# A change to a kernel

A Trainium2 kernel in raw Bass. Each change is traced through the code before it is run; then its result is given, and at the end why.

## The inputs

From the reference program:

~~~python
D_MODEL = 2048
BATCH = 1
SEQ = 512
DEPTH = 1
DEC_BATCH = 8
DEC_SEQ = 4
PAST_LEN = 2048
PAGE_SIZE = 128
N_HEADS = 8
N_KV_HEADS = 4
Q_PER_KV = N_HEADS // N_KV_HEADS
HEAD_DIM = 64
ROT_DIM = HEAD_DIM // 4
ROPE_THETA = 500000.0
Q_BLOCK = 128
ATT_WIDTH = N_HEADS * 2 * HEAD_DIM
KV_WIDTH = N_KV_HEADS * 2 * HEAD_DIM
LRU_WIDTH = 1024
LRU_BLOCKS = 8
LRU_BLOCK_W = LRU_WIDTH // LRU_BLOCKS
CONV_W = 4
LRU_C = 8.0
N_KEYS = 128
N_EXPERTS = N_KEYS * N_KEYS
PEER_HEADS = 8
PEER_TOPK = 16
PEER_KEY_DIM = 256
PEER_HALF = PEER_KEY_DIM // 2
PEER_POS_BLOCK = 128
RMS_EPS = 1e-6
OFF_Q = ATT_WIDTH
OFF_K = OFF_Q + KV_WIDTH
OFF_V = OFF_K + KV_WIDTH
OFF_L = OFF_V + LRU_WIDTH
OFF_GA = OFF_L + D_MODEL
IN_WIDTH = OFF_GA + D_MODEL
kernel_name = 'hybrid_diffattn_rglru_peer_step'
F32 = jnp.float32
~~~

The reference program's inputs, by name, type and shape:

~~~text
x_prompt: float32 [1, 512, 2048]
x_sample: float32 [8, 4, 2048]
cache_k: float32 [1, 160, 128, 4, 128]
cache_v: float32 [1, 160, 128, 4, 128]
state_conv: float32 [1, 8, 3, 1024]
state_h: float32 [1, 8, 1024]
page_table: int32 [8, 16]
norm1_g: float32 [1, 2048]
w_in: float32 [1, 2048, 7168]
lambda_q1: float32 [1, 64]
lambda_k1: float32 [1, 64]
lambda_q2: float32 [1, 64]
lambda_k2: float32 [1, 64]
subln_g: float32 [1, 128]
conv_w: float32 [1, 4, 1024]
conv_b: float32 [1, 1024]
lru_wa: float32 [1, 8, 128, 128]
lru_ba: float32 [1, 1024]
lru_wx: float32 [1, 8, 128, 128]
lru_bx: float32 [1, 1024]
lru_lambda: float32 [1, 1024]
w_att_up: float32 [1, 1024, 2048]
w_lru_up: float32 [1, 1024, 2048]
w_out: float32 [1, 2048, 2048]
norm2_g: float32 [1, 2048]
peer_wq: float32 [1, 2048, 2048]
peer_k1: float32 [1, 128, 128]
peer_k2: float32 [1, 128, 128]
peer_u: float32 [1, 16384, 2048]
peer_v: float32 [1, 16384, 2048]
final_g: float32 [2048]
~~~

## The kernel

This version passes the check below. Parts that the changes do not touch are left out, as marked.

~~~python
from contextlib import ExitStack, contextmanager
import numpy as np
import concourse.bass as bass
from concourse import mybir
F32 = mybir.dt.float32
I32 = mybir.dt.int32
U32 = mybir.dt.uint32
ALU = mybir.AluOpType
ACT = mybir.ActivationFunctionType
AX = mybir.AxisListType
P = 128
D = 2048
DC = D // P
SEQ, NB, NT = 512, 8, 4
TB = SEQ // P
# ... lines 16 to 18 left out
NH, NG, HD = 8, 4, 64
# ... lines 20 to 23 left out
NK, PH, TOPK = 128, 8, 16
SLOTS = PH * TOPK
HF = P // 2
EPS = 1e-6
LAM_INIT = 0.8 - 0.6 * float(np.exp(-0.3 * 0))
HC = 256
COL_Q, COL_K, COL_V, COL_L, COL_GA, COL_GL = 0, 1024, 1536, 2048, 3072, 5120
NEG = -1e30
C_ID, C_CAUSAL, C_NEW, C_COMB, C_CS, C_ISC, C_REP, C_IOTA, C_ONE, C_PAGE, C_SEL, C_TOK = (
# ... lines 33 to 39 left out
    bb, g, comp, r, t = p // 64, p // 16 % 4, p // 8 % 2, p // 4 % 2, p % 4
    key = np.arange(NS)
    for pair in range(NB // 2):
        seen = (key[None, :] // NT == (2 * pair + bb)[:, None]) & (key[None, :] % NT <= t[:, None])
# ... lines 44 to 46 left out
    for tb in range(TB + 1):
# ... lines 48 to 60 left out
class Steps:
    def __init__(self, eng, sem):
        self.eng, self.sem, self.n = eng, sem, 0
    def did(self, ins):
        ins.then_inc(self.sem, 1)
        self.n += 1
# ... lines 67 to 72 stand in the diff
NB0 = [0, 2]
RING, RING2 = 6, 5
# ... lines 75 to 79 left out
def build_trunk(nc, io):
    with ExitStack() as ctx:
        def sem(name):
            return ctx.enter_context(nc.semaphore(name))
        AREA = 53100
        area = ctx.enter_context(nc.sbuf_tensor("area", [P, AREA], F32))
        PS = ctx.enter_context(nc.psum_tensor("PS", [P, 8, 512], F32))
        def at(off, words, spec=None, **dims):
            assert off + words <= AREA
            v = area[:, off:off + words]
            return v.rearrange(spec, **dims) if spec else v
        RING_AT, XN_AT, H0_AT, E0_AT = 0, 12288, 16384, 20480
        W_AT, X1_AT, L_AT, F_AT = 21312, 29504, 34112, 36416
# ... lines 93 to 95 left out
        Xn = [at(XN_AT + s * D, D) for s in range(2)]
        h0 = at(H0_AT, 2 * D, "p (b n) -> p b n", b=2)
        h1 = at(X1_AT, 3 * D, "p (b n) -> p b n", b=3)
        eid0 = at(E0_AT, 256).bitcast(I32)
        gate0 = at(E0_AT + 256, 256)
# ... lines 101 to 110 left out
        ident, causal = const[:, C_ID:C_ID + P], const[:, C_CAUSAL:C_CAUSAL + P]
# ... lines 112 to 117 left out
        gT = small(33)
        ssq = small(5)
        rstd = small(5)
# ... lines 121 to 125 left out
        stats = small(64)
# ... lines 127 to 129 left out
        eps = small(1)
# ... lines 131 to 138 stand in the diff
        def store(eng, dst, src):
# ... lines 140 to 146 left out
        xp = io["x_prompt"][0].rearrange("(b p) d -> b p d", p=P)
        xsm = io["x_sample"].rearrange("b t d -> (b t) d")
        NCH = D // HC
# ... lines 150 to 158 left out
        s_row = [sem(f"row_slot{s}_in") for s in range(RING)]
        s_used = sem("rows_used")
        s_gelu = sem("gelu")
        eid1 = at(44608, GN[1]).bitcast(I32)
# ... lines 163 to 169 stand in the diff
            earlier = [e for e in range(c) if SLOT[e] == SLOT[c]]
# ... lines 171 to 174 left out
        def slot_col(tile0, tile1, tb, j):
            tile, first = (tile0, tb * P) if tb < 2 else (tile1, (tb - 2) * P)
            return tile[:, first + j:first + j + 1]
        def fetch_rows(g_, upto):
            for c in range(fetched[0], min(upto, N_COLS)):
                table, tb, j = COLS[c]
                if LAST[c] is not None:
                    g_.wait_ge(s_used, LAST[c] + 1)
                if tb >= 2 and table == 0 and j % 16 == 0:
                    g_.wait_ge(s_route, (0, PH, 2 * PH)[tb - 2] + j // 16 + 1)
                g_.indirect_dma_start(ring[SLOT[c]], None, io[("peer_u", "peer_v")[table]][0],
# ... lines 186 to 191 stand in the diff
                row, act = ring[SLOT[c]], slot_col(acts0, acts1, tb, j)
# ... lines 193 to 204 left out
        def act_cols(tile0, tile1, tb):
            n = P if tb < TB else NS
            tile, first = (tile0, tb * P) if tb < 2 else (tile1, (tb - 2) * P)
# ... lines 208 to 219 left out
        xs = at(0, 5 * D, "p (b n) -> p b n", b=5)
        junk = at(F_AT, 2 * D, "p (b n) -> p b n", b=2)
# ... lines 222 to 230 left out
        s_x = [sem(f"x_in{tb}") for tb in range(5)]
        s_sq, s_ms, s_root = sem("squares"), sem("mean_squares"), sem("root")
        s_xs, s_tr, s_ev_a, s_ev_v = sem("x_scaled"), sem("x_transposed"), sem("evac_scalar"), sem("evac_vector")
        s_gT, s_gTe, s_pT, s_pTe = sem("gains_tr"), sem("gains_ready"), sem("prm_tr"), sem("prm_ready")
        s_lamw, s_lame = sem("lam_parts"), sem("lam_exp")
# ... lines 236 to 242 stand in the diff
                    act.wait_ge(s_ones, 1)
                for i, tb in enumerate(tbs):
                    if k == 0:
                        act.wait_ge(s_x[tb], 16)
                    if i >= 2:
                        act.wait_ge(s_sq, before + i - 1)
                    act.activation(junk2[:rows(tb), i % 2, :], src(tb), ACT.Square,
                                   accum_out=ssq[:rows(tb), tb:tb + 1]).then_inc(s_sq, 1)
# ... lines 251 to 269 left out
            def scale_block(v, tb, out):
                v.tensor_scalar(out, src(tb), rstd[:rows(tb), tb:tb + 1], None, ALU.mult).then_inc(s_xs, 1)
            def evac_vector(v, i, tb):
                for q in (1, 3):
# ... lines 274 to 278 left out
                    ins.then_inc(s_ev_v, 1)
            def turn(pe, i, tb, block):
# ... lines 281 to 287 stand in the diff
                                           ident[:rows(tb), :rows(tb)])
                    ins.then_inc(s_tr, 1)
            return squares, evac_scalar, scale, scale_block, evac_vector, turn
        def xnT_part(tb, d):
# ... lines 292 to 303 stand in the diff
                        sp_.dma_start(gains[16:32, :], io["norm2_g"][0].rearrange("(k p) -> k p", p=P)).then_inc(s_prm, 16)
# ... lines 305 to 310 stand in the diff
                act.dma_start(prm[24:32, :], io["state_h"][0]).then_inc(s_prm, 16)
# ... lines 312 to 314 left out
                for r, name in enumerate(("lambda_q1", "lambda_k1", "lambda_q2", "lambda_k2")):
                    act.dma_start(lamq[:, r, :], io[name][0].partition_broadcast(P)).then_inc(s_lamq, 16)
# ... lines 317 to 322 left out
            def _(v):
                v.memset(ssq, 1.0).then_inc(s_ones, 1)
                scale(v)
                v.wait_ge(s_lamq, 64)
                for a in range(2):
# ... lines 328 to 342 stand in the diff
                pe.wait_ge(s_const, 16)
                pe.wait_ge(s_prm, 16 * 10)
                pe.transpose(PS[:, 7, 0:33], gains[0:33, :], ident[0:33, 0:33]).then_inc(s_gT, 1)
# ... lines 346 to 353 stand in the diff
        s_ab, s_tm, s_sr, s_lru = sem("a_and_tanh"), sem("one_minus_a2"), sem("root_u"), sem("lru_block")
# ... lines 355 to 358 left out
        s_S, s_nb, s_p, s_dg = sem("scores"), sem("neg_max"), sem("exp"), sem("diagonals")
# ... lines 360 to 371 left out
# ... lines 372 to 378 stand in the diff
# ... lines 379 to 437 left out
# ... lines 438 to 446 stand in the diff
# ... lines 447 to 452 left out
                    for c in range(2, 8):
# ... lines 454 to 456 left out
                        for m, name in enumerate(("lru_wa", "lru_wx")):
# ... lines 458 to 463 stand in the diff
# ... lines 464 to 466 left out
                        for d in range(DC):
# ... lines 468 to 473 stand in the diff
                        for i, tb in enumerate(tbs):
# ... lines 475 to 489 left out
                def _(act):
                    if g == 0:
                        act.wait_ge(s_spl[0], 1)
                        act.activation(sp[:, 1, :], sp[:, 0, :], ACT.Exp, scale=-1.0).then_inc(s_spl[1], 1)
                    for n in range(LB):
                        act.wait_ge(s_xl, 8 * g + n + 1)
                        ins = act.activation(xlP[:, n, 3:3 + PN], PS[:, n % 4, 0:PN], ACT.Copy)
# ... lines 497 to 502 stand in the diff
# ... lines 503 to 505 left out
                            act.activation(dst, PS[:rows(tb), 4 + k % 2, 0:HC], ACT.Copy).then_inc(s_qkve, 1)
# ... lines 507 to 512 left out
                        act.activation(th[:, 0:n_], rg[:, a, 0:n_], ACT.Tanh, scale=-1.0).then_inc(s_ab, 1)
                        act.wait_ge(s_tm, 8 * g + c + 1)
                        act.activation(uu[:, 0:n_], th[:, 0:n_], ACT.Sqrt).then_inc(s_sr, 1)
# ... lines 516 to 522 stand in the diff
# ... lines 523 to 587 left out
                    if g == 0:
# ... lines 589 to 594 stand in the diff
        lastrows = at(W_AT + 4128, LW)
        def stage2(g, columns):
            tbs, nb, r0 = TBS[g], NBG[g], NB0[g]
            kp = io["k_prompt"][0, 0].rearrange("(b p) g c -> b p (g c)", p=P)
# ... lines 599 to 605 stand in the diff
# ... lines 606 to 609 left out
                    for i, tb in enumerate(tbs):
# ... lines 611 to 622 left out
                        v.tensor_tensor(t2, tmp[:, 2], tmp[:, 3], ALU.add).then_inc(s_rope, 1)
# ... lines 624 to 626 left out
# ... lines 627 to 634 stand in the diff
# ... lines 635 to 650 left out
                def _(act):
                    for i, tb in enumerate(tbs):
                        for q in range(3):
                            n = 3 * i + q
                            dst = (qT[g][:, 4 * q:4 * q + 4, i * P:i * P + rows(tb)] if q < 2
                                   else kT[:, :, tb * P:tb * P + rows(tb)])
                            act.wait_ge(s_qkt, 3 * r0 + n + 1)
                            act.activation(dst, PS[:, n % 4, :].rearrange("p (j t) -> p j t", j=4)[:, :, 0:rows(tb)],
                                           ACT.Copy).then_inc(s_qke, 1)
                @block.sync
                def _(sp_):
# ... lines 662 to 666 left out
                    if g:
# ... lines 668 to 670 left out
# ... lines 671 to 676 stand in the diff
# ... lines 677 to 687 left out
        PAIRS = NB // 2
# ... lines 689 to 694 left out
        def load_cache(g_, i):
            pr, what, bb, hf = i // 8, i // 4 % 2, i // 2 % 2, i % 2
# ... lines 697 to 700 left out
        def stage3(g, columns):
            its = [(h, qb) for h in range(NH) for qb in TBS[g][:2]]
# ... lines 703 to 714 stand in the diff
                        h, qb = its[it]
                        if it >= 3:
                            pe.wait_ge(s_p, b0 + it - 2)
                        for c in range(2):
                            ins = pe.matmul(PS[:, c + 2 * (it % 3), 0:(qb + 1) * P], qT[g][64 * c:64 * c + 64, h, q_cols(qb)],
                                            kT[64 * c:64 * c + 64, h // 2, 0:(qb + 1) * P], start=True, stop=True)
                        ins.then_inc(s_S, 1)
# ... lines 722 to 790 left out
                def _(act):
# ... lines 792 to 813 left out
                    if g:
                        act.wait_ge(s_qbd, 1)
                        for c in range(2):
                            for gg in range(NG):
                                for r in range(2):
                                    col = 16 * gg + 8 * c + 4 * r
                                    act.activation(
                                        qbd[64 * c:64 * c + 64, :, gg, col:col + 4],
# ... lines 822 to 835 stand in the diff
                            if jwhat == 0:
                                g_.wait_ge(s_T, 32 * jp + 8 * (jn + 1))
                            else:
                                g_.wait_ge(s_v, 4 * jp + jn + 1)
                        load_cache(g_, i)
                        ahead = base + per * pr + keys_cols * min(i % 8 + 1, 6) // 6
# ... lines 842 to 847 stand in the diff
                        bb, u = n // 16, n % 16
# ... lines 849 to 942 left out
                def _(v):
                    for pr in range(PAIRS):
# ... lines 945 to 954 left out
                        v.wait_ge(s_ps, pr + 1)
                        steps_v.did(v.tensor_tensor(sst[:, 6:7], sst[:, 4:5], sst[:, 5:6], ALU.add))
                        steps_v.settle()
                        steps_v.did(v.reciprocal(sst[:, 7:8], sst[:, 6:7]))
                        steps_v.settle()
# ... lines 960 to 965 stand in the diff
# ... lines 966 to 968 left out
# ... lines 969 to 975 stand in the diff
# ... lines 976 to 987 left out
# ... lines 988 to 995 stand in the diff
# ... lines 996 to 1020 left out
                def _(act):
                    act.wait_ge(s_ams, g + 1)
                    act.activation(ars, ars, ACT.Sqrt).then_inc(s_art, 1)
                    if g:
                        gelu(act, 0)
                    for i in range(NCH):
                        for part, dst, tile_done, s in ((0, sga, s_ga, s_sga), (1, sgl, s_gl, s_sgl)):
                            for x in range(2):
                                act.wait_ge(tile_done, 16 * g + 2 * i + x + 1)
                                act.activation(dst[:, 2 * (i % 2) + x, 0:n_], PS[:, 4 * part + 2 * (i % 2) + x, 0:n_],
                                               ACT.Sigmoid).then_inc(s, 1)
                @block.vector
                def _(v):
# ... lines 1034 to 1037 left out
                    v.tensor_scalar(ars.rearrange("p (k t) -> p k t", k=8), PS[:, :, 0:n_],
                                    1.0 / P, EPS, ALU.mult, ALU.add).then_inc(s_ams, 1)
                    v.wait_ge(s_art, g + 1)
                    steps_v.did(v.reciprocal(ars, ars))
# ... lines 1042 to 1047 stand in the diff
                        use_some(v, columns)
                        for x in range(2):
# ... lines 1050 to 1052 left out
                            v.tensor_tensor(dst, sga[:, b, 0:n_], PS[:, b, 0:n_], ALU.mult).then_inc(s_mA, 1)
# ... lines 1054 to 1063 stand in the diff
                        sp_.dma_start(h[:rows(tb), i, :], xp[tb] if tb < TB else xsm).then_inc(s_xr, 16)
                    for c in range(2, NCH):
                        sp_.wait_ge(s_o, o0 + nb * (c - 1))
                        load_w(sp_, c % 2, w_out[:, :, HC * c:HC * (c + 1)])
                    for a in range(2):
                        sp_.wait_ge(s_o, o0 + nb * (NCH - 1 + a))
# ... lines 1070 to 1077 stand in the diff
                        wait_w(pe, c % 2)
                        for i, tb in enumerate(tbs):
                            k = c * nb + i
                            if k >= 8:
                                pe.wait_ge(s_hadd, o0 + k - 7)
                            for d in range(DC):
                                ins = pe.matmul(PS[:rows(tb), k % 8, 0:HC], mT[g][:, d, i * P:i * P + rows(tb)], W[:, c % 2, d, :],
                                                start=d == 0, stop=d == DC - 1)
                            ins.then_inc(s_o, 1)
                @block.scalar
                def _(act):
                    if g:
                        gelu(act, 1)
                @block.vector
                def _(v):
                    if g:
                        coefs(v, 1)
                    v.wait_ge(s_xr, 16 * (NB0[g] + nb))
                    for c in range(NCH):
                        use_some(v, columns)
                        for i, tb in enumerate(tbs):
                            k = c * nb + i
# ... lines 1100 to 1105 stand in the diff
        gfb = at(41024, D)
        xn2T = mT
        def stage7(g, columns):
# ... lines 1109 to 1118 stand in the diff
                        sp_.dma_start(kk[:, a, :], io[f"peer_k{a + 1}"][0]).then_inc(s_kk, 16)
                @block.scalar
                def _(act):
                    squares(act)
                    act.wait_ge(s_kkt, g + 1)
                    act.activation(kkT, PS[:, 4, 0:2 * NK].rearrange("p (a n) -> p a n", a=2), ACT.Copy).then_inc(s_kke, 1)
# ... lines 1125 to 1132 stand in the diff
                    for i in range(2):
                        scale_block(v, tbs[i], xsc[:, i, :])
                    for i, tb in enumerate(tbs):
                        evac_vector(v, i, tb)
                        if i + 2 < len(tbs):
                            v.wait_ge(s_tr, seen + 4 * (i + 1))
                            scale_block(v, tbs[i + 2], xsc[:rows(tbs[i + 2]), i % 2, :])
                    use_some(v, columns)
                @block.tensor
                def _(pe):
                    pe.wait_ge(s_kk, 32 * (g + 1))
                    for a in range(2):
                        ins = pe.transpose(PS[:, 4, a * NK:(a + 1) * NK], kk[:, a, :], ident)
# ... lines 1146 to 1153 stand in the diff
                at_[0] += words
                return at(at_[0] - words, words, spec, **dims)
# ... lines 1156 to 1163 left out
            best = room(16 * nb, "p (b k) -> p b k", b=nb)
            sel = room(16 * nb, "p (b k) -> p b k", b=nb).bitcast(U32)
# ... lines 1166 to 1183 stand in the diff
                    for a in range(2):
                        sp_.wait_ge(s_qp, 2 * (PH - 1 + a))
                        load_w(sp_, a, w_in[:, :, COL_L + HC * a:COL_L + HC * (a + 1)])
                @block.tensor
                def _(pe):
# ... lines 1189 to 1197 left out
                    def scores(c):
                        pe.wait_ge(s_qpe, 2 * c + 2)
                        if c >= 2:
                            pe.wait_ge(s_l1, c - 1)
                        for i, tb in enumerate(tbs):
                            for u in range(2):
# ... lines 1204 to 1229 stand in the diff
                            did(v.max(vals[:, i, u, 0:8], ks[i][:, u]))
# ... lines 1231 to 1257 left out
                        for i in range(nb):
                            did(v.max(best[:, i, 8:16], cand2[:, i]))
# ... lines 1260 to 1266 stand in the diff
                        did(v.tensor_scalar(selp[:, 1, :], flat, 15, None, ALU.bitwise_and))
# ... lines 1268 to 1274 left out
                        for u in range(2):
# ... lines 1276 to 1280 left out
                            did(v.tensor_tensor(picked.rearrange("p (b k) i -> p b k i", b=nb),
                                                eq.rearrange("p (b k) i -> p b k i", b=nb),
                                                idxf[:, :, u, :].unsqueeze(2).broadcast_to([P, nb, 16, 16]), ALU.mult))
                            settle()
# ... lines 1285 to 1305 stand in the diff
        lists = at(35648, 3 * 256, "p (a t) -> p a t", a=3)
# ... lines 1307 to 1339 left out
        def stage9():
# ... lines 1341 to 1353 left out
            def root(act, n):
# ... lines 1355 to 1367 left out
                act.activation(junk2[0:np_], src, ACT.Square, accum_out=fsq[0:np_, tb:tb + 1]).then_inc(s_ysq, 1)
# ... lines 1369 to 1375 stand in the diff
                        sp_.dma_start(vrows[n % 3], io["peer_v"][0][NK * n:NK * (n + 1), :]).then_inc(s_vin[n % 3], 16)
                    sp_.dma_start(gfb, io["norm2_g"][0].partition_broadcast(P)).then_inc(s_g2, 16)
# ... lines 1378 to 1402 left out
                def _(g_):
                    fetch_rows(g_, N_COLS)
# ... lines 1405 to 1555 left out
                def _(v):
# ... lines 1557 to 1737 left out
                    for n in range(4):
# ... lines 1739 to 1756 stand in the diff
        'peer_k2', 'peer_u', 'peer_v', 'final_g']
_OUTS = {'y_prompt': (1, SEQ, D), 'y_sample': (NB, NT, D), 'k_prompt': (1, 1, SEQ, NG, P), 'v_prompt': (1, 1, SEQ, NG, P),
         'conv_prompt': (1, 1, CW - 1, LW), 'h_prompt': (1, 1, LW), 'k_sample': (1, NB, NT, NG, P),
         'v_sample': (1, NB, NT, NG, P), 'conv_sample': (1, NB, CW - 1, LW), 'h_sample': (1, NB, LW)}
def kernel(**inputs):
# ... lines 1762 to 1764 left out
    arrays, io = {}, {}
    for name in _INS + ['const']:
        a = np.ascontiguousarray(inputs[name]) if name != 'const' else shape_constants()
        arrays[f"in_{name}_dram"] = a
        io[name] = nc.dram_tensor(f"in_{name}_dram", a.shape, mybir.dt.from_np(a.dtype), kind="ExternalInput").ap()
    for name, shape in _OUTS.items():
        io[name] = nc.dram_tensor(f"out_{name}_dram", shape, F32, kind="ExternalOutput").ap()
# ... lines 1772 to 1774 left out
~~~

## The check

Each version is built for the chip and then run in the instruction-level simulator with its race detector on. The run must end, and the outputs must be finite and agree with the reference within bounds. A version can fail by a data race, a semaphore race, a deadlock, NaN or inf, wrong values, a read of memory that it has not written, or a refusal by the build. The simulator fills memory that was never written with NaN and refuses most reads of bytes that still belong to an earlier tile.

## Change 1, to the kernel above

~~~diff
--- before.py
+++ after.py
@@ -67,6 +67,23 @@
         return ins
     def settle(self):
         self.eng.wait_ge(self.sem, self.n)
+class Part:
+    def __init__(self):
+        self.programs = {}
+    def __enter__(self):
+        return self
+    def __exit__(self, *_):
+        return None
+    def sync(self, f):
+        self.programs["sync"] = f
+    def gpsimd(self, f):
+        self.programs["gpsimd"] = f
+    def tensor(self, f):
+        self.programs["tensor"] = f
+    def scalar(self, f):
+        self.programs["scalar"] = f
+    def vector(self, f):
+        self.programs["vector"] = f
 TBS = [[0, 1], [2, 3, 4]]
 GN = [256, 256 + NS]
 NBG = [2, 3]
@@ -131,8 +148,33 @@
         g08 = small(1)
         def rows(tb):
             return P if tb < TB else NS
-        def block_():
-            return nc.Block(no_gpsimd_drain=True)
+        def run(*parts):
+            with nc.Block(no_gpsimd_drain=True) as block:
+                @block.sync
+                def _(sp_):
+                    for p in parts:
+                        if "sync" in p.programs:
+                            p.programs["sync"](sp_)
+                @block.gpsimd
+                def _(g_):
+                    for p in parts:
+                        if "gpsimd" in p.programs:
+                            p.programs["gpsimd"](g_)
+                @block.tensor
+                def _(pe):
+                    for p in parts:
+                        if "tensor" in p.programs:
+                            p.programs["tensor"](pe)
+                @block.scalar
+                def _(act):
+                    for p in parts:
+                        if "scalar" in p.programs:
+                            p.programs["scalar"](act)
+                @block.vector
+                def _(v):
+                    for p in parts:
+                        if "vector" in p.programs:
+                            p.programs["vector"](v)
         steps_v = Steps(nc.vector, sem("vector_steps"))
         out_done = sem("out_done")
         outs = [0]
@@ -163,7 +205,7 @@
         gate1 = at(44608 + GN[1], GN[1])
         acts1 = at(44608 + 2 * GN[1], GN[1])
         s_route = sem("late_heads_routed")
-        fetched, used = [0], [0]
+        fetched, used, planned = [0], [0], [0]
         SLOT = [c % RING if c < RING_END else (c - RING_END) % RING2 for c in range(N_COLS)]
         NTH, LAST = [], []
         for c in range(N_COLS):
@@ -186,6 +228,10 @@
                                       bass.IndirectOffsetOnAxis(ap=slot_col(eid0, eid1, tb, j), axis=0)
                                       ).then_inc(s_row[SLOT[c]], 16)
                 fetched[0] = c + 1
+        def fetch_for(g_, columns):
+            planned[0] += columns
+            if columns:
+                fetch_rows(g_, planned[0] + RING)
         def use_rows(v, upto):
             for c in range(used[0], upto):
                 table, tb, j = COLS[c]
@@ -236,7 +282,8 @@
         s_spl = [sem(f"softplus_{k}") for k in range(2)]
         s_ones = sem("ssq_set")
         def transposed_norm(k, tbs, src, dst, gcol, junk2):
-            before = (0, 5, 7)[k]
+            before = (0, 2, 4, 7)[k]
+            first = (0, 2, None, 4)[k]
             nb, lo = len(tbs), tbs[0]
             def squares(act):
                 if k == 0:
@@ -281,7 +328,7 @@
                 pe.wait_ge(s_xs, before + i + 1)
                 for q in range(4):
                     if i:
-                        pe.wait_ge((s_ev_a, s_ev_v)[q % 2], 2 * (before + i - 1) + q // 2 + 1)
+                        pe.wait_ge((s_ev_a, s_ev_v)[q % 2], 2 * (first + i - 1) + q // 2 + 1)
                     for j in range(4):
                         d = 4 * q + j
                         ins = pe.transpose(PS[:, q, j * P:j * P + rows(tb)], block[:, d * P:(d + 1) * P],
@@ -292,12 +339,13 @@
             g, first = (0, tb * P) if tb < 2 else (1, (tb - 2) * P)
             return xnT[g][:, d, first:first + rows(tb)]
         squares, evac_scalar, scale, scale_block, evac_vector, turn = transposed_norm(
-            0, [0, 1, 2, 3, 4], lambda tb: xs[:rows(tb), tb, :], xnT_part, 0, junk)
-        with block_() as block:
+            0, [0, 1], lambda tb: xs[:rows(tb), tb, :], xnT_part, 0, junk)
+        stage0 = Part()
+        with stage0 as block:
             @block.sync
             def _(sp_):
-                for tb in range(5):
-                    sp_.dma_start(xs[:rows(tb), tb, :], xp[tb] if tb < TB else xsm).then_inc(s_x[tb], 16)
+                for tb in range(2):
+                    sp_.dma_start(xs[:, tb, :], xp[tb]).then_inc(s_x[tb], 16)
                     if tb == 0:
                         sp_.dma_start(const, io["const"]).then_inc(s_const, 16)
                         sp_.dma_start(gains[0:16, :], io["norm1_g"][0].rearrange("(k p) -> k p", p=P)).then_inc(s_prm, 16)
@@ -305,6 +353,8 @@
                         sp_.dma_start(gains[32:33, :], io["subln_g"]).then_inc(s_prm, 16)
                 for a in range(2):
                     load_w(sp_, a, w_in[:, :, COL_L + HC * a:COL_L + HC * (a + 1)])
+                for tb in range(2, 5):
+                    sp_.dma_start(xs[:rows(tb), tb, :], xp[tb] if tb < TB else xsm).then_inc(s_x[tb], 16)
             @block.scalar
             def _(act):
                 act.dma_start(prm[0:24, :], io["state_conv"][0].rearrange("b j c -> (b j) c")).then_inc(s_prm, 16)
@@ -328,15 +378,15 @@
                     ins = v.tensor_tensor_reduce(lamp[:, a, :], lamq[:, 2 * a, :], lamq[:, 2 * a + 1, :], 1.0, 0.0,
                                                  ALU.mult, ALU.add, stats[:, a:a + 1])
                 ins.then_inc(s_lamw, 1)
-                for tb in range(5):
-                    scale_block(v, tb, xs[:rows(tb), tb, :])
+                for tb in range(2):
+                    scale_block(v, tb, xs[:, tb, :])
                 v.wait_ge(s_gT, 1)
                 v.tensor_copy(gT, PS[:, 7, 0:33]).then_inc(s_gTe, 1)
                 v.wait_ge(s_pT, 1)
                 v.tensor_copy(prmT, PS[:, 6, 0:320].rearrange("p (n c) -> p n c", n=LB)).then_inc(s_pTe, 1)
                 v.wait_ge(s_gTe, 1)
                 v.wait_ge(s_pTe, 1)
-                for tb in range(5):
+                for tb in range(2):
                     evac_vector(v, tb, tb)
             @block.tensor
             def _(pe):
@@ -346,8 +396,8 @@
                 for n in range(LB):
                     ins = pe.transpose(PS[:, 6, 40 * n:40 * n + 40], prm[0:40, n * P:(n + 1) * P], ident[0:40, 0:40])
                 ins.then_inc(s_pT, 1)
-                for tb in range(5):
-                    turn(pe, tb, tb, xs[:rows(tb), tb, :])
+                for tb in range(2):
+                    turn(pe, tb, tb, xs[:, tb, :])
         s_xl, s_xle, s_pad = sem("xl_tile"), sem("xl_evac"), sem("conv_rows")
         s_wab = [sem(f"lru_w{a}_in") for a in range(2)]
         s_xc, s_gate, s_sig, s_la = sem("xc_ready"), sem("gates_psum"), sem("gates"), sem("log_a")
@@ -372,7 +422,8 @@
         s_kk, s_kkt, s_kke = sem("peer_keys_in"), sem("peer_keys_T"), sem("peer_keys_sbuf")
         s_qp, s_qpe = sem("query_tile"), sem("query_evac")
         s_ks, s_l1, s_rel, s_gexp = sem("key_scores"), sem("key_scores_read"), sem("gate_logits"), sem("gate_exp")
-        s_g2 = sem("norm2_gain_in")
+        s_g2, s_routed = sem("norm2_gain_in"), sem("routed")
+        s_ev_x, s_rx = sem("evac_late_x"), sem("late_x_rstd")
         s_gf, s_eps, s_ysq, s_root2, s_y, s_sum = (sem("final_gain_in"), sem("eps_set"), sem("y_squares"),
                                                   sem("y_root"), sem("y_ready"), sem("samples_summed"))
         qk = at(F_AT, 3 * 1536, "p (b n) -> p b n", b=3)
@@ -438,9 +489,11 @@
         def stage1(g, columns):
             n_, tbs, nb, q0 = GN[g], TBS[g], NBG[g], 8 * NB0[g]
             PN = 256
-            with block_() as block:
+            with Part() as block:
                 @block.sync
                 def _(sp_):
+                    if g:
+                        sp_.wait_ge(s_ks, PH)
                     for n in range(2):
                         for m, name in enumerate(("lru_wa", "lru_wx")):
                             sp_.dma_start(wab[:, n, m, :], io[name][0, n]).then_inc(s_wab[n], 16)
@@ -458,6 +511,8 @@
                             sp_.dma_start(wab[:, c % 2, m, :], io[name][0, c]).then_inc(s_wab[c % 2], 16)
                 @block.tensor
                 def _(pe):
+                    if g:
+                        pe.wait_ge(s_ev_x, 4 * nb)
                     for n in range(LB):
                         c, j = n // 2, n % 2
                         if j == 0:
@@ -468,6 +523,8 @@
                             ins = pe.matmul(PS[:, n % 4, 0:n_], W[:, c % 2, d, j * P:(j + 1) * P], xnT[g][:, d, :],
                                             start=d == 0, stop=d == DC - 1)
                         ins.then_inc(s_xl, 1)
+                    if g:
+                        pe.wait_ge(s_l1, PH)
                     for c in range(8):
                         a = c % 2
                         wait_w(pe, a)
@@ -497,6 +554,9 @@
                         if g:
                             ins = act.activation(xlS[:, n, :, 3:7], b_t(PS[:, n % 4, PN:n_]), ACT.Copy)
                         ins.then_inc(s_xle, 1)
+                    if g:
+                        act.wait_ge(s_rel, 1)
+                        act.activation(gate0, gate0, ACT.Exp).then_inc(s_gexp, 1)
                     for c in range(8):
                         a = c % 2
                         for i, tb in enumerate(tbs):
@@ -516,7 +576,9 @@
                 @block.gpsimd
                 def _(g_):
                     if columns:
-                        fetch_rows(g_, used[0] + sum(columns) + RING)
+                        g_.wait_ge(s_routed, 1)
+                        g_.wait_ge(s_tr, 4 * (4 + NBG[1]))
+                        fetch_for(g_, sum(columns))
                 @block.vector
                 def _(v):
                     if g == 0:
@@ -589,6 +651,7 @@
                         steps_v.did(v.tensor_copy(carry[:, :, 0:3], xlP[:, :, PN:PN + 3]))
                         steps_v.did(v.tensor_copy(carry[:, :, 3:4], lruT[0][:, :, PN - 1:PN]))
                         steps_v.settle()
+            return block
         qT = [at(W_AT, NH * GN[g], "p (h t) -> p h t", h=NH) for g in range(2)]
         rtmp = at(W_AT + 2304, 2 * 4 * 192, "p (b a g e) -> p b a g e", b=2, a=4, g=24)
         last = at(W_AT + 3840, LB * 36, "p (n c) -> p n c", n=LB)
@@ -599,7 +662,7 @@
             vp = io["v_prompt"][0, 0].rearrange("(b p) g c -> b p (g c)", p=P)
             ks = io["k_sample"][0].rearrange("b t g c -> (b t) (g c)")
             vs = io["v_sample"][0].rearrange("b t g c -> (b t) (g c)")
-            with block_() as block:
+            with Part() as block:
                 @block.vector
                 def _(v):
                     if g:
@@ -627,8 +690,7 @@
                     use_some(v, columns)
                 @block.gpsimd
                 def _(g_):
-                    if columns:
-                        fetch_rows(g_, used[0] + RING)
+                    fetch_for(g_, columns)
                 @block.tensor
                 def _(pe):
                     if g:
@@ -671,6 +733,7 @@
                         store(sp_, io["conv_prompt"][0, 0], lastrows[32:35, :])
                         store(sp_, io["h_prompt"][0], lastrows[35:36, :])
                     sp_.wait_ge(out_done, 16 * outs[0])
+            return block
         pb = at(F_AT, 2 * 2 * SEQ, "p (b c k) -> p b c k", b=2, c=2)
         wTb = at(F_AT + 2048, 2 * SEQ, "p (b k) -> p b k", b=2)
         dg = at(F_AT + 3072, 2 * 2 * P, "p (b c k) -> p b c k", b=2, c=2)
@@ -703,12 +766,12 @@
             b0 = 16 * g
             def q_cols(qb):
                 return slice((qb % 2) * P, (qb % 2 + 1) * P)
-            with block_() as block:
+            with Part() as block:
                 @block.gpsimd
                 def _(g_):
                     if g:
                         load_cache(g_, 0)
-                        fetch_rows(g_, used[0] + columns * len(its) + RING)
+                        fetch_for(g_, columns * len(its))
                 @block.tensor
                 def _(pe):
                     def scores(it):
@@ -822,14 +885,15 @@
                                         qT[1][64 * c:64 * c + 64, 2 * gg + r, 256:288].rearrange("p (b t) -> p b t", b=NB),
                                         ACT.Copy)
                         act.activation(kTn, kT[:, :, SEQ:T], ACT.Copy)
+            return block
         def stage4(keys_cols, values_cols):
-            base = used[0]
             per = keys_cols + values_cols
-            with block_() as block:
+            with Part() as block:
                 @block.gpsimd
                 def _(g_):
+                    base = planned[0]
                     for i in range(1, 32):
-                        pr, what, bb, hf = i // 8, i // 4 % 2, i // 2 % 2, i % 2
+                        pr = i // 8
                         if i >= 3:
                             j = i - 3
                             jp, jwhat, jn = j // 8, j // 4 % 2, j % 4
@@ -842,6 +906,7 @@
                         if i % 8 >= 6:
                             ahead += values_cols * (i % 8 - 5) // 2
                         fetch_rows(g_, ahead + RING)
+                    planned[0] += PAIRS * per
                 @block.tensor
                 def _(pe):
                     def turn_keys(pr, n):
@@ -960,6 +1025,7 @@
                         v.tensor_scalar(comb, const[:, C_COMB:C_COMB + 64], sst[:, 7:8], csel, ALU.mult,
                                         ALU.mult).then_inc(s_c64, 1)
                         use_some(v, values_cols)
+            return block
         sga = at(41024, 4 * 288, "p (x t) -> p x t", x=4)
         sgl = at(42176, 4 * 288, "p (x t) -> p x t", x=4)
         def stage5(g, columns):
@@ -969,7 +1035,7 @@
             def load_up(sp_, i):
                 sp_.dma_start(up[:, 0:AC, :], w_att_up[:, :, HC * i:HC * (i + 1)]).then_inc(s_w2, 16)
                 sp_.dma_start(up[:, AC:DC, :], w_lru_up[:, :, HC * i:HC * (i + 1)]).then_inc(s_w2, 16)
-            with block_() as block:
+            with Part() as block:
                 @block.sync
                 def _(sp_):
                     for i in range(NCH):
@@ -988,8 +1054,7 @@
                     load_w(sp_, 1, w_out[:, :, HC:2 * HC])
                 @block.gpsimd
                 def _(g_):
-                    if columns:
-                        fetch_rows(g_, used[0] + columns * NCH + RING)
+                    fetch_for(g_, columns * NCH)
                 @block.tensor
                 def _(pe):
                     pe.wait_ge(s_asq, g + 1)
@@ -1042,6 +1107,14 @@
                     steps_v.settle()
                     v.scalar_tensor_tensor(af, af, g08, ars, ALU.mult, ALU.mult).then_inc(s_attn, 1)
                     if g:
+                        v.wait_ge(s_gexp, 1)
+                        gates, sums = gate0.rearrange("p (h k) -> p h k", k=16), stats[:, 16:32]
+                        steps_v.did(v.tensor_reduce(sums, gates, AX.X, ALU.add))
+                        steps_v.settle()
+                        steps_v.did(v.reciprocal(sums, sums))
+                        steps_v.settle()
+                        steps_v.did(v.tensor_tensor(gates, gates, sums.unsqueeze(2).broadcast_to([P, 16, 16]), ALU.mult))
+                        steps_v.settle()
                         coefs(v, 0)
                     v.wait_ge(s_attn, g + 1)
                     for i in range(NCH):
@@ -1054,10 +1127,11 @@
                             steps_v.did(v.tensor_tensor(sgl[:, b, 0:n_], sgl[:, b, 0:n_], PS[:, 4 + b, 0:n_], ALU.mult))
                             steps_v.settle()
                             v.tensor_tensor(dst, dst, sgl[:, b, 0:n_], ALU.add).then_inc(s_mB, 1)
+            return block
         def stage6(g, columns):
             tbs, nb, o0 = TBS[g], NBG[g], 8 * NB0[g]
             h = (h0, h1)[g]
-            with block_() as block:
+            with Part() as block:
                 @block.sync
                 def _(sp_):
                     for i, tb in enumerate(tbs):
@@ -1070,8 +1144,7 @@
                         load_w(sp_, a, w_q[:, :, HC * a:HC * (a + 1)])
                 @block.gpsimd
                 def _(g_):
-                    if columns:
-                        fetch_rows(g_, used[0] + columns * NCH + RING)
+                    fetch_for(g_, columns * NCH)
                 @block.tensor
                 def _(pe):
                     for c in range(NCH):
@@ -1100,6 +1173,7 @@
                             v.wait_ge(s_o, o0 + k + 1)
                             dst = h[:rows(tb), i, HC * c:HC * (c + 1)]
                             v.tensor_tensor(dst, dst, PS[:rows(tb), k % 8, 0:HC], ALU.add).then_inc(s_hadd, 1)
+            return block
         kkT = at(46368, 2 * NK, "p (a n) -> p a n", a=2)
         kk = at(46112, 2 * P, "p (a n) -> p a n", a=2)
         xsc = at(41024, 2 * D, "p (b n) -> p b n", b=2)
@@ -1109,10 +1183,10 @@
             tbs = TBS[g]
             h = (h0, h1)[g]
             squares, evac_scalar, scale, scale_block, evac_vector, turn = transposed_norm(
-                1 + g, tbs, lambda tb: h[:rows(tb), tb - tbs[0], :],
+                1 + 2 * g, tbs, lambda tb: h[:rows(tb), tb - tbs[0], :],
                 lambda tb, d: xn2T[g][:, d, (tb - tbs[0]) * P:(tb - tbs[0]) * P + rows(tb)], 16, xsc)
-            seen = 4 * (5 + NB0[g])
-            with block_() as block:
+            seen = 4 * (2, 7)[g]
+            with Part() as block:
                 @block.sync
                 def _(sp_):
                     for a in range(2):
@@ -1125,8 +1199,7 @@
                     evac_scalar(act)
                 @block.gpsimd
                 def _(g_):
-                    if columns:
-                        fetch_rows(g_, used[0] + columns + RING)
+                    fetch_for(g_, columns)
                 @block.vector
                 def _(v):
                     scale(v)
@@ -1146,8 +1219,13 @@
                     ins.then_inc(s_kkt, 1)
                     for i, tb in enumerate(tbs):
                         turn(pe, i, tb, xsc[:rows(tb), i % 2, :])
+            return block
         SUMS = 8 * 16 + 8
+        gfb0 = at(L_AT, D)
+        junk3 = at(10240, D)
         def stage8():
+            late = TBS[1]
+            before = 4
             tbs, nb, n_ = TBS[0], NBG[0], GN[0]
             at_ = [0]
             def room(words, spec=None, **dims):
@@ -1166,18 +1244,15 @@
             selp = room(32 * nb, "p (a m) -> p a m", a=2).bitcast(U32)
             selpf = room(32 * nb, "p (a m) -> p a m", a=2)
             pick = room(32 * nb, "p (a m) -> p a m", a=2)
-            rel = room(16 * nb, "p (b k) -> p b k", b=nb)
-            gexp = room(16 * nb, "p (b k) -> p b k", b=nb)
-            gsum = room(nb)
-            assert at_[0] <= 12288
+            assert at_[0] <= 4096
             qc = at(43072, 2 * 2 * n_, "p (a u t) -> p a u t", a=2, u=2)
             def key_scores(c, i, u=slice(0, 2)):
                 bank = 4 + 2 * (c % 2) + i // 2
                 return PS[:, bank, (i % 2) * 2 * NK:(i % 2 + 1) * 2 * NK].rearrange("p (u n) -> p u n", u=2)[:, u]
-            with block_() as block:
+            with Part() as block:
                 @block.sync
                 def _(sp_):
-                    sp_.dma_start(gfb, io["norm2_g"][0].partition_broadcast(P)).then_inc(s_g2, 16)
+                    sp_.dma_start(gfb0, io["norm2_g"][0].partition_broadcast(P)).then_inc(s_g2, 16)
                     for c in range(2, PH):
                         sp_.wait_ge(s_qp, 2 * (c - 1))
                         load_w(sp_, c % 2, w_q[:, :, HC * c:HC * (c + 1)])
@@ -1204,26 +1279,77 @@
                                 ins = pe.matmul(key_scores(c, i, u)[0:rows(tb)], qc[:, c % 2, u, i * P:i * P + rows(tb)],
                                                 kkT[:, u, :], start=True, stop=True)
                         ins.then_inc(s_ks, 1)
+                    def turn_late(i):
+                        tb = late[i]
+                        pe.wait_ge(s_xs, before + i + 1)
+                        for q in range(4):
+                            n = 4 * i + q
+                            if n >= 2:
+                                pe.wait_ge(s_ev_x, n - 1)
+                            for j in range(4):
+                                d = 4 * q + j
+                                ins = pe.transpose(PS[:, 5 + 2 * (n % 2), j * P:j * P + rows(tb)],
+                                                   xs[:rows(tb), tb, d * P:(d + 1) * P], ident[:rows(tb), :rows(tb)])
+                            ins.then_inc(s_tr, 1)
                     for c in range(PH + 1):
                         if c < PH:
                             queries(c)
-                        if c:
+                        if c == PH:
+                            scores(c - 1)
+                        if c >= 6:
+                            turn_late(c - 6)
+                        if 0 < c < PH:
                             scores(c - 1)
                 @block.scalar
                 def _(act):
+                    def square(i):
+                        tb = late[i]
+                        act.wait_ge(s_x[tb], 16)
+                        if i:
+                            act.wait_ge(s_sq, before + i)
+                        act.activation(junk3[:rows(tb)], xs[:rows(tb), tb, :], ACT.Square,
+                                       accum_out=ssq[:rows(tb), tb:tb + 1]).then_inc(s_sq, 1)
+                    def take_late(i):
+                        tb = late[i]
+                        for q in range(4):
+                            n = 4 * i + q
+                            act.wait_ge(s_tr, 4 * before + n + 1)
+                            for j in range(4):
+                                d = 4 * q + j
+                                ins = act.activation(xnT_part(tb, d), PS[:, 5 + 2 * (n % 2), j * P:j * P + rows(tb)],
+                                                     ACT.Copy, scale=gT[:, d:d + 1])
+                            ins.then_inc(s_ev_x, 1)
                     for c in range(PH + 1):
                         if c < PH:
                             for u in range(2):
                                 act.wait_ge(s_qp, 2 * c + u + 1)
                                 act.activation(qc[:, c % 2, u, :], PS[:, 2 * (c % 2) + u, 0:n_], ACT.Copy).then_inc(s_qpe, 1)
-                        if c:
-                            act.wait_ge(s_rel, c)
-                            act.activation(gexp, rel, ACT.Exp).then_inc(s_gexp, 1)
+                        if c == 0:
+                            square(0)
+                        if c == 1:
+                            square(1)
+                            square(2)
+                        if c == 4:
+                            act.wait_ge(s_ms, 3)
+                            act.activation(rstd[:, 2:5], rstd[:, 2:5], ACT.Sqrt).then_inc(s_root, 1)
+                        if c == 5:
+                            act.wait_ge(s_rx, 1)
+                            for tb in late:
+                                act.activation(xs[:rows(tb), tb, :], xs[:rows(tb), tb, :], ACT.Copy,
+                                               scale=rstd[:rows(tb), tb:tb + 1]).then_inc(s_xs, 1)
+                        if c >= 6:
+                            take_late(c - 6)
                 @block.vector
                 def _(v):
                     did, settle = steps_v.did, steps_v.settle
                     tiles = [(i, u) for i in range(nb) for u in range(2)]
                     for head in range(PH):
+                        if head == 2:
+                            v.wait_ge(s_sq, before + 3)
+                            v.tensor_scalar(rstd[:, 2:5], ssq[:, 2:5], 1.0 / D, EPS, ALU.mult, ALU.add).then_inc(s_ms, 1)
+                        if head == 3:
+                            v.wait_ge(s_root, 3)
+                            v.reciprocal(rstd[:, 2:5], rstd[:, 2:5]).then_inc(s_rx, 1)
                         ks = [key_scores(head, i) for i in range(nb)]
                         v.wait_ge(s_ks, head + 1)
                         for i, u in tiles:
@@ -1260,7 +1386,13 @@
                         settle()
                         for i in range(nb):
                             did(v.max_index(sel[:, i, 8:16], best[:, i, 8:16], cand2[:, i]))
-                        v.tensor_tensor(rel, best, best[:, :, 0:1].broadcast_to([P, nb, 16]), ALU.subtract).then_inc(s_rel, 1)
+                        cols = slice(16 * head, 16 * head + 16)
+                        ins = v.tensor_tensor(gate0.rearrange("p (b m) -> p b m", b=2)[:, :, cols], best,
+                                              best[:, :, 0:1].broadcast_to([P, nb, 16]), ALU.subtract)
+                        if head == PH - 1:
+                            ins.then_inc(s_rel, 1)
+                        else:
+                            did(ins)
                         settle()
                         flat = sel.rearrange("p b k -> p (b k)")
                         did(v.tensor_scalar(selp[:, 0, :], flat, 4, None, ALU.logical_shift_right))
@@ -1285,21 +1417,15 @@
                             did(v.tensor_reduce(pick[:, u, :], picked, AX.X, ALU.add))
                         settle()
                         pk = pick.rearrange("p u (b k) -> p u b k", b=nb)
-                        cols = slice(16 * head, 16 * head + 16)
                         did(v.scalar_tensor_tensor(eid0.rearrange("p (b m) -> p b m", b=2)[:, :, cols],
                                                    pk[:, 0, 0:2], float(NK), pk[:, 1, 0:2], ALU.mult, ALU.add))
-                        v.wait_ge(s_gexp, head + 1)
-                        did(v.tensor_reduce(gsum, gexp, AX.X, ALU.add))
-                        settle()
-                        did(v.reciprocal(gsum, gsum))
-                        settle()
-                        did(v.tensor_tensor(gate0.rearrange("p (b m) -> p b m", b=2)[:, :, cols],
-                                            gexp[:, 0:2], gsum[:, 0:2].unsqueeze(2).broadcast_to([P, 2, 16]), ALU.mult))
                         settle()
                     v.wait_ge(s_g2, 16)
                     for b in range(2):
-                        did(v.scalar_tensor_tensor(Xn[b], h0[:, b, :], rstd[:, b:b + 1], gfb, ALU.mult, ALU.mult))
-                    settle()
+                        ins = v.scalar_tensor_tensor(Xn[b], h0[:, b, :], rstd[:, b:b + 1], gfb0, ALU.mult, ALU.mult)
+                    ins.then_inc(s_routed, 1)
+                    v.wait_ge(s_routed, 1)
+            return block
         DENSE = (1, 2)
         NH1 = NK // 2
         spread = [at(o, 32 * 256, "p (i t) -> p i t", i=32) for o in (W_AT, F_AT)]
@@ -1369,7 +1495,7 @@
                 act.wait_ge(s_ysq, n + 1)
                 act.activation(frs[0:np_, tb:tb + 1], fsq[0:np_, tb:tb + 1], ACT.Sqrt, bias=eps[0:np_],
                                scale=1.0 / D).then_inc(s_root2, 1)
-            with block_() as block:
+            with Part() as block:
                 @block.sync
                 def _(sp_):
                     def chunk(n):
@@ -1739,18 +1865,22 @@
                         finish(n)
                     use_rows(v, N_COLS)
                     finish(4)
-        for g in range(2):
-            stage1(g, [6] + [8] * 8 if g else None)
-            stage2(g, 4 if g else 0)
-            stage3(g, 1 if g else 0)
-            if g:
-                stage4(22, 8)
-            stage5(g, 10 if g else 0)
-            stage6(g, 6 if g else 0)
-            stage7(g, 8 if g else 0)
-            if g == 0:
-                stage8()
-        stage9()
+            return block
+        run(stage0)
+        run(stage1(0, None))
+        run(stage2(0, 0))
+        run(stage3(0, 0))
+        run(stage5(0, 0))
+        run(stage6(0, 0))
+        run(stage7(0, 0))
+        run(stage8(), stage1(1, [6] + [8] * 8))
+        run(stage2(1, 4))
+        run(stage3(1, 1))
+        run(stage4(22, 8))
+        run(stage5(1, 10))
+        run(stage6(1, 6))
+        run(stage7(1, 8))
+        run(stage9())
 _INS = ['x_prompt', 'x_sample', 'cache_k', 'cache_v', 'state_conv', 'state_h', 'page_table', 'norm1_g', 'w_in',
         'lambda_q1', 'lambda_k1', 'lambda_q2', 'lambda_k2', 'subln_g', 'conv_w', 'conv_b', 'lru_wa', 'lru_ba',
         'lru_wx', 'lru_bx', 'lru_lambda', 'w_att_up', 'w_lru_up', 'w_out', 'norm2_g', 'peer_wq', 'peer_k1',
~~~

### Trace

1. Hunks in order.
- `Part` stores programs per engine; `run` emits them as sync, gpsimd, tensor, scalar, vector.
- `planned` and `fetch_for` replace `used[0]` in the gpsimd code.
- `transposed_norm`: `before = (0, 2, 4, 7)[k]` and a new `first`.
- Stage 0 handles x blocks 0 and 1 only; blocks 2 to 4 are loaded into `xs` and left there.
- New semaphores `s_routed`, `s_ev_x`, `s_rx`.
- Stage 1 with g=1: waits on `s_ks`, `s_ev_x`, `s_l1`, an Exp on `gate0`, gpsimd waits on `s_routed` and `s_tr`.
- Stages 2 to 7 return parts; stage 4 takes `base` from `planned`; stage 5 normalises `gate0`.
- Stage 7: k is 1 or 3, `seen = 4 * (2, 7)[g]`.
- Stage 8: `gfb0` at L_AT, `junk3` at 10240, scratch at most 4096 words, late norm through banks 5 and 7, gates left as logits.
- The final list merges stage 8 with stage 1 of g=1.

2. Do the counts of `s_xs`, `s_sq` and `s_tr` agree? Stage 0 adds 2, 2 and 8. Stage 7(0) adds 2, 2 and 8, with `before`=2 and `seen`=8. Stage 8 adds 3, 3 and 12 from 4, 4 and 16. Stage 7(1) starts at 7, 7 and 28; `before`=7 and `seen`=28 match. The evacuation semaphores get 4 in stage 0 and 4 in stage 7(0), since late blocks use `s_ev_x`; `first` = 0, 2, 4 fits. `s_ms` and `s_root` rise once per norm, giving 1, 2, 3, 4; stage 8 waits for 3. The waits in the left-out part of `scale` are not shown, but k=3 fits a count of k+1.

3. Squares in stage 8: `square(0)` at c=0, then `square(1)` waits for 4+1=5 and `square(2)` for 6, so `junk3` is never overwritten while in flight. Vector at head 2 waits for 7 and reads `ssq[:, 2:5]`. Column 4 has only 32 real partitions; `v.memset(ssq, 1.0)` wrote the rest. At c=4 ScalarE waits for `s_ms` 3 and takes the root. Vector waits for `s_root` 3 at head 3 and inverts; ScalarE waits for `s_rx` 1 at c=5 and scales `xs` in place. Each read has a semaphore in front.

4. Can that cycle? Vector at head 3 needs ScalarE at c=4, hence queries(4), which follow scores(2) on TensorE. scores(2) needs `s_l1` 1, given by head 0. ScalarE at c=5 needs queries(5), behind scores(3), which needs `s_l1` 2 from head 1. ScalarE then needs `s_rx` from the start of head 3, and evacuates queries(5) before that wait. Head 2 needs scores(2) and squares issued at c=1. No cycle.

5. TensorE late blocks. c=6: queries(6), `turn_late(0)`, scores(5). Tiles n=0 and 1 go to banks 5 and 7; n=2 waits for `s_ev_x` 1, n=3 for 2. ScalarE at c=6 evacuates queries(6) and enters `take_late(0)`, waiting for `s_tr` 17 to 20. c=7: n=4 waits for 3. c=8: scores(7) comes first, then n=8 to 11, the last waiting for 10. All are supplied. Since nb=2, `i // 2` is 0 and key scores occupy banks 4 and 6, queries 0 to 3, late tiles 5 and 7: no shared bank.

6. Is `qc` overwritten while scores read it? ScalarE writes the slot of c=7 after `s_qp` 15; queries(7) follow scores(5) on TensorE, and matmuls complete in program order by the Trainium skill's TensorE page. Closed.

7. Merge on TensorE: xl tiles use banks 0 to 3 after `pe.wait_ge(s_ev_x, 4 * nb)` = 12, which also covers all of `xnT[1]`; the last query evacuations were awaited as `s_qpe` 16 in scores(7). The later loop uses banks 4 and up after `s_l1` 8. The release is meant to follow the vector reads; its own line is left out, but scores rely on it in the same role. W slots 0 and 1 are refilled after `s_qp` 14 and 16, when their last readers have finished.

8. Merge on sync and ScalarE: `wab` loads wait for `s_ks` 8, so every query and score matmul is done and `xn2T[0]`, `qc` and `kkT` are dead. xl evacuations wait for `s_xl`, later still. Could they hit what vector still reads, `gfb0` at 34112 to 36160, `h0` or the scratch below 4096? The addresses of `xlP` and `wab` are left out. Between X1_AT and F_AT there are 4608 words of `xnT[1]` (16*288) and 2304 words (8*288), the size of the lru output. `qk` takes 36416 to 41024. `lruT` output is produced in the vector stream after Xn, and vector waits for `s_routed`. Nothing printed overlaps.

9. Do the late x blocks survive? They lie at 4096 to 10240. The g=1 stages run the same code with the ring over 0 to 12288, so shared scratch cannot lie there. Stage 8 scratch ends by 4096 and `junk3` starts at 10240. The ring opens only after `s_routed` 1 and `s_tr` 4*7=28, when the last transpose has read `xs`; `junk3` writes precede that through `s_sq`, `s_rx`, `s_xs`. The scratch total cannot be formed from printed lines. The visible pieces are `best` and `sel` 32 each, `selp`, `selpf` and `pick` 64 each; plausible candidate and comparison arrays are 512 each, so the assertion can hold, without proof.

10. Gates: heads 0 to 6 are counted by `did` and settled, head 7 raises `s_rel` to 1. ScalarE waits for 1 after its xl tiles, so the Exp reads complete logits; no vector step in stage 8 waits for it. The first printed consumer is `coefs(v, 0)` in stage 5, behind `s_gexp` 1 and the division, with a settle after each step. gates is 16 groups of 16 and sums is 16 wide: two blocks by eight heads. Any use of `s_rel` or `s_gexp` in stage 9 is left out.

11. Xn: both `scalar_tensor_tensor` are issued, the second raises `s_routed`. VectorE is a strict FIFO, and the `eid0` writes were settled before. Indirect fetches therefore see final indices.

12. Fetch plan: stage 1 plans 6+64=70, stage 2 adds 4, stage 3 adds 16, stage 4 starts at 90 and adds 120, stage 5 adds 80, stage 6 adds 48, stage 7 adds 8. These equal the vector uses, so each limit is the old one. The `what, bb, hf` names removed in stage 4 are recomputed in `load_cache`.

13. Emission order: stage 2 formerly emitted vector first, now sync first. Its `out_done` wait uses `outs[0]`; the printed stores there are all on sync. Stage 0 is now emitted late, yet the names it prints are not visibly rebound.

14. Weighing: the riskiest new access is the ring fetch over `xs` and scratch, closed by `g_.wait_ge(s_tr, 4 * (4 + NBG[1]))` with `s_routed`. The remaining doubt is in unseen lines: scratch size, `xlP` address, stage 9 counts. The forecast is a pass.

Verdict before the run: it passes the check (chance of passing: 80 in 100).

### Result

The version passed the check. It also gave the right result on a Trainium2 chip.

## Why change 1 passed

A near version failed with a data race:

~~~text
RaceCondition: Single-core race (core 0)
WRITE(area) without proper synchronization with prior op READ(area) which is PE instruction #1956, but this WRITE is only synchronized with PE instructions through #1955. The current op is SDMA packets on SWDGE queue 0 (qPoolDynamic) engines 0,1,2,3,4,5,6,7,8,9,10,11,12,13,14,15 (#4 on engine 0).
Prior Instruction I-4078 :  PE Matmult wait:S[evac_late_x]>=7 out=[dt.float32@PS_set+2560:[[4096, 128], [1, 32]]] in=[dt.float32@area_set+51600:[[53100, 32], [1, 32]], dt.float32@area_set+8192:[[53100, 32], [1, 128]]] start_tensor_calc=True stop_tensor_calc=True is_transpose=True tile_size=(32, 128) tile_position=(0, 0) 
[cut]
~~~

From that version to this one:

~~~diff
--- before.py
+++ after.py
@@ -578,4 +578,5 @@
                     if columns:
                         g_.wait_ge(s_routed, 1)
+                        g_.wait_ge(s_tr, 4 * (4 + NBG[1]))
                         fetch_for(g_, sum(columns))
                 @block.vector
~~~

The weak place is the row ring, which covers the memory where the late x blocks wait. Block 4 lies in `area` from word 8192. `turn_late(2)` transposes it after `scores(7)`.

`s_routed` does not order that read. VectorE raises it after head 7, which waits on TensorE only through `s_ks` 8, and `scores(7)` gives that count before `turn_late(2)` starts.

The line that holds is `g_.wait_ge(s_tr, 4 * (4 + NBG[1]))`, which is 28. Stage 0 and stage 7 of g=0 add 8 each, and the late blocks add 12. So 28 is met only when the last late transpose has completed.

The near version lacks exactly this line. Its message names a transpose that waits for `S[evac_late_x]>=7`, so n=8, with output at word 2560 (bank 5) and input at 8192 on 32 partitions. That is the first tile of block 4. The SWDGE write was ordered with PE only through #1955, likely the last matmul of `scores(7)`. The write is likely a row fetch into slot 4.

The rule comes from the code and the message: a wait on one reader's chain does not cover a later reader on TensorE.

The trace in hindsight. The forecast was right. Step 9 decided it: it placed the late blocks at 4096 to 10240 and opened the ring only after `s_routed` 1 and `s_tr` 28. Step 14 named the same access and line. Neither step said that `s_routed` alone leaves `turn_late(2)` uncovered, though step 5 has the needed order.



Step 8 rested on left-out addresses of `xlP` and `wab`. Step 9 guessed at scratch sizes, step 10 left stage 9's semaphore counts open, and step 13 relied on printed stores only. The build settles that the scratch assertion holds. The simulator pass shows no race or stall in the doubts about addresses and counts, and the chip run gave the right result.

To carry over. When a merge lets a DMA refill memory that another stage still reads, list every reader and writer of those bytes and check that the DMA's waits cover the last one on each engine, including reads issued after the increment that looks like the end of the stage.
